# A change to a kernel

A Trainium2 kernel in raw Bass. Each change is traced through the code before it is run; then its result is given, and at the end why.

## The inputs

From the reference program:

~~~python
D_MODEL = 1024
BATCH = 1
SEQ = 512
DEPTH = 2
CHUNK = 64
MEM_LEN = 256
EPS = 1e-6
NEG_INF = -1e30
A_Q_HEADS = 8
A_KV_HEADS = 2
A_HEAD_DIM = 64
A_WINDOW = 128
A_WIN_CHUNKS = A_WINDOW // CHUNK
A_WIDTH = A_Q_HEADS * A_HEAD_DIM
B_HEADS = 4
B_KEY_DIM = 128
B_VAL_DIM = 128
B_WIDTH = B_HEADS * B_VAL_DIM
ROT_BASE = 10000.0
C_WIDTH = D_MODEL
C_CONV = 3
X_HEADS = 4
X_HEAD_DIM = D_MODEL // X_HEADS
EVEN_SPLITS = (A_WIDTH,
               A_KV_HEADS * A_HEAD_DIM,
               A_KV_HEADS * A_HEAD_DIM,
               A_WIDTH,
               B_HEADS * B_KEY_DIM,
               B_HEADS * B_KEY_DIM,
               B_WIDTH,
               B_WIDTH)
EVEN_IN = sum(EVEN_SPLITS)
EVEN_SPLIT_POINTS = tuple(int(p) for p in np.cumsum(EVEN_SPLITS)[:-1])
MIX_WIDTH = A_WIDTH + B_WIDTH
ODD_IN = 4 * C_WIDTH
N_EVEN = (DEPTH + 1) // 2
N_ODD = DEPTH // 2
DEPTH_2 = 1
POOL_WINDOWS = (2, 4, 8, 16)
POOL_GROUPS = 4
POOL_GROUP_DIM = D_MODEL // 8
MLA_HEADS = 8
def setup_inputs(seed=0):
    out = dict(first_inputs(seed))
    for name, value in second_inputs(seed + 1).items():
        if name != "x":
            out[name + "_2"] = value
    return out
def setup_inputs(seed=0):
    import zlib
    import numpy as np
    out = dict(_drawn_inputs(seed))
    spreads = {}
    factors = {'e_norm': 3.01,
     'e_sink': 64.0,
     'o_norm': 2.917,
     'o_conv_b': 3.846,
     'c_norm': 8.0,
     'c_mem_norm': 8.0,
     'gate_b_2': 6.28,
     'q_norm_g_2': 5.214,
     'kv_norm_g_2': 5.827,
     'mem_norm_g_2': 8.0,
     'b_router_group_2': 64.0,
     'b_router_expert_2': 31.384,
     'pool_scale_2': 8.0,
     'ffn_norm_g_2': 4.813}
    for name, (base, spread) in spreads.items():
        noise = np.random.default_rng([zlib.crc32(name.encode()), seed]).standard_normal(out[name].shape)
        drawn = base * np.exp(spread * noise) if base else spread * noise
        out[name] = __import__('jax').numpy.asarray(drawn.astype(out[name].dtype))
    for name, factor in factors.items():
        out[name] = (out[name] * factor).astype(out[name].dtype)
    return out
~~~

## The kernel

This version passes the check below. Parts that the changes do not touch are left out, as marked.

~~~python
from contextlib import ExitStack
import numpy as np
import concourse.bass as bass
from concourse import mybir
F32 = mybir.dt.float32
F32R = mybir.dt.float32r
I32 = mybir.dt.int32
ALU = mybir.AluOpType
ACT = mybir.ActivationFunctionType
AX = mybir.AxisListType
P = 128
T = 512
TT = T // P
D = 1024
KT = D // P
# ... lines 16 to 21 left out
BANKS = 4
# ... lines 23 to 54 left out
UNIT0, ACC0, RELEASE = {}, {}, []
_u = _a = _used = 0
for _name, _n, _accs, _ends in STREAM:
    UNIT0[_name], ACC0[_name] = _u, _a
# ... lines 59 to 82 left out
def build(nc, stream, x_in, mem_in, mem2_in, vectors, tables, decay, window, causal, pool_edge, positions, ident_in,
          router_w, router_b, iota_in, slot_in, before_in, w_gu, w_dn, out):
    ctx = ExitStack()
    with ctx:
        def sb(name, shape, dt=F32):
            return ctx.enter_context(nc.sbuf_tensor(name, shape, dt))
        def sem(name):
            return ctx.enter_context(nc.semaphore(name))
        X = sb("X", [P, KT, T])
        xa_hi = sb("xa_hi", [P, KT, T], F32R)
        xa_lo = sb("xa_lo", [P, KT, T], F32R)
        yb_hi = sb("yb_hi", [P, KT, T], F32R)
# ... lines 95 to 99 left out
        RB = sb("RB", [P, T])
# ... lines 101 to 132 left out
        G = ps("G", [P, BANKS, T])
        S = ps("S", [P, 2, T])
        TR = ps("TR", [P, T])
        O = ps("O", [P, T])
        def V(name, j):
            return vec[:, VECTORS[name][0] + j:VECTORS[name][0] + j + 1]
        def A(lo, *shape):
            n = int(np.prod(shape))
            v = arena[:, lo:lo + n]
# ... lines 142 to 152 left out
        full = sem("acc_full")
        evac = sem("acc_evacuated")
# ... lines 155 to 163 left out
        gate_done = sem("gate_done")
        y_ready = sem("y_ready")
# ... lines 166 to 169 left out
        s_exp = sem("score_exp")
        s_norm = sem("score_norm")
        t_full = sem("prob_t")
        pt_ready = sem("prob_t_ready")
        o_full = sem("o_full")
        o_free = sem("o_free")
        dve_order = sem("dve_order")
        sd_ready = sem("decayed_ready")
        sd_full = sem("decay_scores")
# ... lines 179 to 184 stand in the diff
        mem_land = [sem(f"mem_landed{i}") for i in range(3)]
        decay_land = sem("decay_landed")
        mla_land = sem("mla_tables_landed")
        edge_land = sem("edge_landed")
        pos_land = sem("positions_landed")
        consts = sem("consts")
        fm_root = sem("first_root")
        fm_mid = sem("second_sum_scaled")
# ... lines 193 to 242 left out
        YB = {}
        n = 0
        for name, k in (("swa", 4), ("ret", 4), ("conv", 8), ("pooled", 4), ("merged", 8)):
            YB[name] = n
# ... lines 247 to 249 left out
        for name, k in (("swa", 4), ("ret", 4), ("conv", 8), ("pooled", 4), ("y_pool", 4), ("merged", 8)):
# ... lines 251 to 254 left out
        for name, k in (("swa", 16), ("x0", 8), ("x1", 8), ("mla", 32), ("x2", 8)):
            SU[name] = n
            n += k
        GB = {}
        n = 0
        for name, k in (("ag", 4), ("bg", 4), ("conv", 8), ("mla", 8), ("pool", 8), ("mem", 8)):
            GB[name] = n
# ... lines 262 to 267 left out
        swaP, swaPT = A(6144, 2, T), A(7168, 2, T)
        decayT = A(1024, 4, T)
        retSD = A(6144, 4, T)
        ret_root, ret_rinv = A(3072, T), A(3584, T)
        e_gs, e_y32, e_gl = A(8192, 2, T), A(9216, 2, T), A(10240, 2, T)
# ... lines 273 to 309 left out
        before = A(10624, P)
# ... lines 311 to 313 left out
        tok_hi = xa_hi[:, :, :].rearrange("p (t a) c -> p t (a c)", t=TT)
        tok_lo = xa_lo[:, :, :].rearrange("p (t a) c -> p t (a c)", t=TT)
        sel = yb_hi[:, 0:4, :].rearrange("p a b -> p (a b)")[:, 0:TT * 2 * P].rearrange("p (t s) -> p t s", t=TT)
        wsel = U[:, 6:8, :].rearrange("p a b -> p (a b)").rearrange("p (t s) -> p t s", t=TT)
        sel_t = [yb_hi[:, 4 + i, :] for i in range(2)]
# ... lines 319 to 323 left out
        silu_g = [RB[:, 0:2 * P], RB[:, 2 * P:4 * P]]
        pair_bank = (O, TR)
        def at(u):
            return u % 4
        def score(u, lo, hi):
            first = ACC0["e_ag"] + u // TT if u < SU["x0"] else 0
            return S[:, at(u), lo:hi] if at(u) < 2 else G[:, (first + at(u)) % BANKS, lo:hi]
        def prob(probs, u, lo, hi):
            return probs[:, at(u), lo:hi] if at(u) < 2 else sq[:, at(u) - 2, lo:hi]
# ... lines 333 to 339 stand in the diff
        @block.sync
        def _(sp):
            sp.dma_start(vec[:, :], vectors).then_inc(vec_land, 16)
            sp.dma_start(w_ring[:, 0, :], stream[0]).then_inc(landed[0], 16)
            for f in range(KT):
                sp.dma_start(X[:, f, :], x_in[:, f, :]).then_inc(x_land[f], 16)
            sp.dma_start(ident[:, :], ident_in).then_inc(boot, 16)
            sp.dma_start(cosT, tables[0]).then_inc(boot, 16)
# ... lines 348 to 359 left out
            sp.wait_ge(y_ready, YB["merged"] + KT)
# ... lines 361 to 364 left out
            sp.wait_ge(full, ACC0["w_out"] + KT)
# ... lines 366 to 407 left out
        def _(act):
            act.wait_ge(consts, 2)
            state = {"high": 0}
            def highs_through(n):
                while state["high"] <= min(n, UNITS_PADDED - 1):
                    m = state["high"]
                    act.wait_ge(landed[m % RING], 16 * (m // RING + 1))
                    if m >= RING:
                        kind, value = RELEASE[m - RING]
                        act.wait_ge(full if kind == "full" else used, value)
                    nc.scalar.activation(hi_ring[:, m % RING, :], w_ring[:, m % RING, :], ACT.Copy).then_inc(high, 1)
                    state["high"] += 1
            def unit_done(name, i):
                highs_through(UNIT0[name] + i + RING)
# ... lines 422 to 431 left out
            def norm_root(name, width):
                i, _, _, n, w, _ = NB[name]
                act.wait_ge(col_full, i + 1)
                nc.scalar.activation(root[:, 0:w // P], O[:, 0:w // P], ACT.Sqrt, bias=eps[:, :],
# ... lines 436 to 454 left out
            def high_of(ready, src, dst):
                act.wait_ge(*ready)
                nc.scalar.activation(dst, src, ACT.Copy).then_inc(y_high, 1)
            def gate(acc, g, logits, result, func, bias=0.0):
                act.wait_ge(evac, acc + 1)
                nc.scalar.activation(result[:, g % 2, :], logits[:, g % 2, :], func, bias=bias).then_inc(gate_done, 1)
            act.wait_ge(vec_land, 16)
            for f in range(KT):
                norm_tile("e", f, X[:, f, :], V("e_norm", f), xa_hi[:, f, :], (x_land[f], 16))
# ... lines 464 to 466 left out
            for name, k in (("e_aq", 4), ("e_ak", 1), ("e_bq", 4), ("e_bk", 4), ("e_av", 1), ("e_bv", 4)):
                for i in range(k):
                    unit_done(name, i)
            def swa_exp(u):
                t = u % TT
                exps(u, 2, P if t == 0 else 2 * P, 64 ** -0.5, swaP, sink=True)
            def swa_copy(u):
                w = 256 if u % TT == 0 else 512
                copy_t(u, swaPT[:, u % 2, 0:w], w)
            for u in range(3):
# ... lines 477 to 484 stand in the diff
                if u == 14:
# ... lines 486 to 491 stand in the diff
                act.wait_ge(rsum, h + 1)
                nc.scalar.activation(ret_root, ret_sums(h), ACT.Sqrt, bias=eps[:, :], scale=1.0 / P).then_inc(rroot, 1)
            def ret_high(h):
                high_of((y_ready, YB["ret"] + h + 1), e_y32[:, h % 2, :], yb_hi[:, 4 + h, :])
# ... lines 496 to 509 stand in the diff
                for f in range(KT):
                    norm_tile(name, f, raw[:, f, :], V(gain, f), mem_hi[:, f, :], (landed_sem, 16))
                unit_done(beside, 0)
                unit_done(beside, 1)
                norm_root(name, D)
                unit_done(beside, 2)
                act.wait_ge(rb_ready, NB[name][0] + 1)
            def residual(stage, norm, gain, split=True):
                for f in range(KT):
                    unit_done(stage, f)
                    norm_tile(norm, f, X[:, f, :], V(gain, f) if gain else None, xa_hi[:, f, :],
                              (evac, ACC0[stage] + f + 1))
            mem_norm("m0", Umem, mem_land[0], "m_norm0", "e_out")
            residual("e_out", "c0", "c_norm0")
            def cross(i, norm):
# ... lines 525 to 534 left out
                for u in range(8):
                    hp, t = divmod(u, TT)
# ... lines 537 to 539 left out
                    if u >= 4:
                        high_of((o_full, OB[f"x{i}"] + u - 3), x_o(u - 4), yb_hi[:, u - 4, :])
                for j in range(4, KT):
                    high_of((o_full, OB[f"x{i}"] + j + 1), x_o(j), yb_hi[:, j, :])
# ... lines 544 to 548 left out
            for f in range(KT):
                for i in range(4):
                    unit_done("conv", 4 * f + i)
                gate(ACC0["conv"] + 4 * f + 3, GB["conv"] + f, c_gl, c_gs, ACT.Silu)
                high_of((y_ready, YB["conv"] + f + 1), c_y32[:, f % 2, :], yb_hi[:, f, :])
# ... lines 554 to 559 left out
            for f in range(KT):
                unit_done("o1", f)
                act.wait_ge(evac, ACC0["o1"] + f + 1)
                nc.scalar.activation(xa_hi[:, f, :], X[:, f, :], ACT.Identity,
# ... lines 564 to 572 left out
            nc.scalar.activation(root[:, :], O[:, 0:4], ACT.Sqrt, bias=eps[:, :], scale=1.0 / D).then_inc(fm_root, 1)
# ... lines 574 to 576 left out
            for j in range(2):
                norm_tile("kvd", j, U[:, 3 + j, :], V("kv_norm", j), lat_hi[:, 3 + j, :],
                          (evac, ACC0["kvd"] + j + 1))
# ... lines 580 to 585 left out
            for j in range(3):
                unit_done("qd", j)
                norm_tile("qd", j, U[:, j, :], V("q_norm", j), lat_hi[:, j, :], (evac, ACC0["qd"] + j + 1))
            base = SU["mla"]
            for half in range(2):
                for name, k in ((f"uv{half}", 1), (f"uk{half}", 1), (f"uq{half}", 3)):
# ... lines 592 to 650 left out
            act.wait_ge(full, ACC0["g_mem"] + 16)
# ... lines 652 to 663 left out
            for i in range(2 * TT):
                act.wait_ge(tm_full, i + 1)
                t, c = divmod(i, 2)
                nc.scalar.activation(tok_hi[:, t, c * T:(c + 1) * T], G[:, i % BANKS, :], ACT.Copy).then_inc(tm_hi, 1)
# ... lines 668 to 709 left out
        def _(dve):
# ... lines 711 to 713 left out
            def note(ins):
                ins.then_inc(dve_order, 1)
                state["n"] += 1
            def settle():
                dve.wait_ge(dve_order, state["n"])
            def do(ins):
                note(ins)
                settle()
            def norm_tile(name, f, src, gain, hi, lo):
                i, base, sbase, n, w, split = NB[name]
                if split:
                    dve.wait_ge(xhi, sbase + f + 1)
                    nc.vector.scalar_tensor_tensor(lo, src, gain, hi, ALU.mult, ALU.subtract).then_inc(xlo, 1)
# ... lines 727 to 753 left out
            def take(a):
                dve.wait_ge(full, a + 1)
            def scaled(a, dst, by, w=T):
                take(a)
                nc.vector.tensor_tensor(dst, G[:, a % BANKS, 0:w], by, ALU.mult).then_inc(evac, 1)
            def by_token(a, dst, col):
                take(a)
                nc.vector.tensor_scalar(dst, G[:, a % BANKS, 0:T], col, None, ALU.mult).then_inc(evac, 1)
            def rotate_pair(a, heads, cos, sin):
# ... lines 763 to 766 left out
                nc.vector.tensor_tensor(rot4[:, 3, :], pB, cos, ALU.mult).then_inc(evac, 1)
                settle()
                dve.wait_ge(evac, a + 1)
                for e in range(2):
                    r = slice(64 * e, 64 * e + 64)
                    note(nc.vector.tensor_tensor(heads[0:64, e, :], rot4[r, 0, :], rot4[r, 1, :], ALU.subtract))
                    ins = nc.vector.tensor_tensor(heads[64:P, e, :], rot4[r, 2, :], rot4[r, 3, :], ALU.add)
                    if e == 0:
                        note(ins)
                ins.then_inc(evac, 1)
                settle()
                dve.wait_ge(evac, a + 2)
            def rotate_swapped(a, b, dst, cos, sin):
                take(b)
                note(nc.vector.tensor_tensor(sq[:, 0, :], G[:, a % BANKS, :], cos, ALU.mult))
                do(nc.vector.tensor_tensor(sq[:, 1, :], G[:, b % BANKS, :], sin, ALU.mult))
                do(nc.vector.tensor_tensor(dst, sq[:, 0, :], sq[:, 1, :], ALU.add))
            def maxima(u, heads, width, scale, mask=None, mask_at=0, sink=None):
                dve.wait_ge(s_full, u + 1)
                s = score(u, 0, heads * width).rearrange("p (h w) -> p h w", h=heads)
                if mask is not None:
                    for h in range(heads):
                        part = score(u, h * width + mask_at, (h + 1) * width)
                        note(nc.vector.tensor_tensor(part, part, mask, ALU.add))
                    settle()
# ... lines 792 to 795 left out
                else:
                    do(nc.vector.scalar_tensor_tensor(mx[:, at(u), 0:heads], mx[:, at(u), 0:heads], scale, sink,
                                                      ALU.mult, ALU.max))
                    note(nc.vector.tensor_scalar(nb[:, at(u), 0:heads], mx[:, at(u), 0:heads], -1.0, None, ALU.mult))
                    nc.vector.tensor_tensor(snk[:, at(u), 0:heads], sink, mx[:, at(u), 0:heads],
                                            ALU.subtract).then_inc(s_max, 1)
                    settle()
            def normalise(u, heads, width, probs, sink=False):
# ... lines 804 to 807 left out
                do(nc.vector.reciprocal(rcp[:, at(u), 0:heads], den[:, at(u), 0:heads]))
                for h in range(heads):
                    part = prob(probs, u, h * width, (h + 1) * width)
                    ins = nc.vector.tensor_scalar(part, part, rcp[:, at(u), h:h + 1], None, ALU.mult)
                    if h < heads - 1:
                        note(ins)
                ins.then_inc(s_norm, 1)
            yl = {"high": 0, "low": 0}
            def low_of(src, hi, lo, signal):
                yl["high"] += 1
                dve.wait_ge(y_high, yl["high"])
                nc.vector.tensor_tensor(lo, src, hi, ALU.subtract).then_inc(signal, 1)
# ... lines 820 to 822 left out
            for f in range(KT):
                norm_tile("e", f, X[:, f, :], V("e_norm", f), xa_hi[:, f, :], xa_lo[:, f, :])
            dve.wait_ge(boot, 64)
            norm_end("e", rc, RB)
            note(nc.vector.tensor_tensor(cosT, cosT, RB[:, :], ALU.mult))
            do(nc.vector.tensor_tensor(sinT, sinT, RB[:, :], ALU.mult))
            for j in range(4):
                scaled(ACC0["e_aq"] + j, aq[:, j, :], RB[:, :])
# ... lines 831 to 833 left out
            note(nc.vector.tensor_tensor(ak[0:64, 0, :], G[0:64, a % BANKS, :], RB[0:64, :], ALU.mult))
            nc.vector.tensor_tensor(ak[64:P, 1, :], G[64:P, a % BANKS, :], RB[64:P, :], ALU.mult).then_inc(evac, 1)
# ... lines 836 to 841 left out
            for t in range(TT):
                for h in range(2):
                    d = slice(64 * h, 64 * h + 64)
                    ins = nc.vector.tensor_scalar(av[:, t, h, d], G[:, a % BANKS, t * P + 64 * h:t * P + 64 * h + 64],
                                                  rc[:, t:t + 1], None, ALU.mult)
                    if (t, h) != (TT - 1, 1):
                        note(ins)
            ins.then_inc(evac, 1)
            for t in range(TT):
                by_token(ACC0["e_bv"] + t, bv[:, t, :], rc[:, t:t + 1])
            def swa_max(u):
                j, t = divmod(u, TT)
                sink = vec[:, VECTORS["sink"][0] + 2 * j:VECTORS["sink"][0] + 2 * j + 2]
                w = P if t == 0 else 2 * P
                maxima(u, 2, w, 64 ** -0.5, swa_m[:, 256 - w:256], 0, sink)
            def swa_low(j):
# ... lines 858 to 905 stand in the diff
                for f in range(KT):
                    norm_tile(name, f, raw[:, f, :], V(gain, f), mem_hi[:, f, :], mem_lo[:, f, :])
            def residual(stage, norm, gain, beside=None, also=None):
                tiles = 0
                for f in range(KT):
                    if beside and f == 2:
                        norm_cols(beside, rcm)
                    a = ACC0[stage] + f
                    take(a)
                    nc.vector.tensor_tensor(X[:, f, :], X[:, f, :], G[:, a % BANKS, :], ALU.add).then_inc(evac, 1)
# ... lines 916 to 919 left out
                    while tiles < (f if not beside or f >= 3 else 0) or f == KT - 1 and tiles < KT:
                        g = tiles
                        norm_tile(norm, g, X[:, g, :], V(gain, g) if gain else None, xa_hi[:, g, :], xa_lo[:, g, :])
# ... lines 923 to 925 left out
            residual("e_out", "c0", "c_norm0", beside="m0")
            def cross(i, norm):
                for j in range(KT):
                    scaled(ACC0[f"k{i}"] + j, xk[:, j, :], RBm[:, :], MEM)
                    if j == 0:
                        norm_end(norm, rc, RB)
# ... lines 932 to 934 left out
                for j in range(KT):
                    scaled(ACC0[f"q{i}"] + j, U[:, j, :], RB[:, :])
# ... lines 937 to 941 left out
                for u in range(8):
# ... lines 943 to 945 left out
                    if u >= 5:
                        low_of(x_o(u - 5), yb_hi[:, u - 5, :], yb_lo[:, u - 5, :], o_free)
                for j in range(3, KT):
                    low_of(x_o(j), yb_hi[:, j, :], yb_lo[:, j, :], o_free)
            cross(0, "c0")
            residual("o0", "o", "o_norm")
            norm_end("o", rc, RB)
            do(nc.vector.memset(c_z[:, 0:2], 0.0))
            for f in range(KT):
                a = ACC0["conv"] + 4 * f
                scaled(a, c_gb, RB[:, :])
                scaled(a + 1, c_gc, RB[:, :])
                scaled(a + 2, c_u, RB[:, :])
                dve.wait_ge(evac, a + 3)
# ... lines 960 to 964 left out
                g = GB["conv"] + f
                scaled(a + 3, c_gl[:, g % 2, :], RB[:, :])
                dve.wait_ge(gate_done, g + 1)
                nc.vector.tensor_tensor(c_y32[:, f % 2, :], c_cv, c_gs[:, g % 2, :], ALU.mult).then_inc(y_ready, 1)
                low_of(c_y32[:, f % 2, :], yb_hi[:, f, :], yb_lo[:, f, :], y_low)
# ... lines 970 to 974 left out
            for f in range(KT):
                take(ACC0["o1"] + f)
                nc.vector.tensor_tensor(X[:, f, :], X[:, f, :], G[:, (ACC0["o1"] + f) % BANKS, :],
                                        ALU.add).then_inc(evac, 1)
                dve.wait_ge(xhi, split0 + f + 1)
                nc.vector.scalar_tensor_tensor(xa_lo[:, f, :], X[:, f, :], fm_gain[:, f:f + 1], xa_hi[:, f, :],
# ... lines 981 to 1028 left out
            nc.vector.tensor_copy(RBf, O[:, :]).then_inc(rb_ready, 1)
# ... lines 1030 to 1042 left out
            nc.vector.tensor_copy(krope[0:64, 0, :], b_tmp[0:64, :]).then_inc(evac, 1)
            nc.vector.tensor_copy(krope[64:P, 1, :], b_tmp[64:P, :]).then_inc(evac, 1)
            dve.wait_ge(evac, a + 2)
# ... lines 1046 to 1053 left out
            for half in range(2):
                if half:
                    dve.wait_ge(o_full, 24 + 4)
# ... lines 1057 to 1072 left out
                for e in range(2):
                    a = ACC0[f"uq{half}"] + 4 + 2 * e
                    take(a + 1)
                    nc.vector.tensor_tensor(sq[:, 0, :], G[:, a % BANKS, :], cosq, ALU.mult).then_inc(evac, 1)
                    do(nc.vector.tensor_tensor(sq[:, 1, :], G[:, (a + 1) % BANKS, :], sinq, ALU.mult))
                    dve.wait_ge(evac, a + 1)
                    nc.vector.tensor_tensor(qrope[:, e, :], sq[:, 0, :], sq[:, 1, :], ALU.add).then_inc(evac, 1)
                    dve.wait_ge(evac, a + 2)
# ... lines 1081 to 1094 left out
            for f in range(KT):
# ... lines 1096 to 1098 left out
                dve.wait_ge(gate_done, g + 1)
                take(a + 1)
                nc.vector.tensor_tensor(U[:, f, :], G[:, (a + 1) % BANKS, :], b_gs[:, g % 2, :],
                                        ALU.mult).then_inc(evac, 1)
# ... lines 1103 to 1109 left out
            for g in range(4):
                a = ACC0["pool"] + g
                scaled(a, pu[:, 16:16 + T], RB[:, :])
                dve.wait_ge(evac, a + 1)
# ... lines 1114 to 1123 left out
                nc.vector.tensor_tensor(y[:, 0:16], y[:, 0:16], pu[:, 16:32], ALU.subtract).then_inc(y_ready, 1)
# ... lines 1125 to 1129 left out
            for g in range(4):
                a = ACC0["pool_w"] + g
                take(a)
                nc.vector.tensor_scalar(p_y32[:, g % 2, :], G[:, a % BANKS, :], V("pool_scale", g), None,
                                        ALU.mult).then_inc(evac, 1)
                low_of(p_y32[:, g % 2, :], yb_hi[:, 4 + g, :], yb_lo[:, 4 + g, :], y_low)
            def branch(stage, g0, last=False):
                for f in range(0, KT, 2):
# ... lines 1138 to 1140 left out
                    for e in range(2):
                        dve.wait_ge(gate_done, g0 + f + e + 1)
                        take(a + 2 + e)
                        nc.vector.tensor_tensor(b_tmp, G[:, (a + 2 + e) % BANKS, :], b_gs[:, (g0 + f + e) % 2, :],
                                                ALU.mult).then_inc(evac, 1)
                        dve.wait_ge(evac, a + 3 + e)
                        ins = nc.vector.tensor_tensor(U[:, f + e, :], U[:, f + e, :], b_tmp, ALU.add)
                        if last:
                            ins.then_inc(y_ready, 1)
                            dve.wait_ge(y_ready, YB["merged"] + f + e + 1)
# ... lines 1151 to 1172 left out
            def router_input(f):
                dve.wait_ge(evac, ACC0["w_out"] + f + 1)
# ... lines 1175 to 1211 left out
            for f in range(KT):
                nc.vector.tensor_tensor(U[:, f, :], U[:, f, :], RB[:, :], ALU.mult).then_inc(h2_ready, 1)
# ... lines 1214 to 1255 left out
            def gathered(it):
                for b in range(2, 4):
                    dve.wait_ge(ga_full, it * 4 + (b + 1))
                    nc.vector.tensor_copy(xg[:, 2 * b:2 * b + 2, :], G[:, b, :].rearrange("p (a b) -> p a b", b=2 * P)
# ... lines 1260 to 1265 left out
            def quad(it, r, before=True, more=True):
# ... lines 1267 to 1270 left out
                def results(p):
                    for c in range(2 * p, 2 * p + 2):
                        dve.wait_ge(ys_h, it * 4 + (c + 1))
                        nc.vector.scalar_tensor_tensor(ys_lo[:, c, :], G[:, c, :], wslot[:, p:p + 1],
# ... lines 1275 to 1278 left out
                for p in range(2):
                    dve.wait_ge(st_full, it * 2 + (p + 1))
                    nc.vector.tensor_scalar(sel_t[p], G[:, 2 + p, :], 0.0, None, ALU.is_gt).then_inc(st_ready, 1)
                    nc.vector.tensor_reduce(wslot[:, p:p + 1], G[:, 2 + p, :], AX.X, ALU.add).then_inc(ws_ready, 1)
# ... lines 1283 to 1311 left out
            norm_end("f2", rc, RB)
            for f in range(KT):
                nc.vector.scalar_tensor_tensor(U[:, f, :], X[:, f, :], V("final2", f), RB[:, :], ALU.mult,
                                               ALU.mult).then_inc(fin, 1)
        @block.tensor
        def _(pe):
# ... lines 1318 to 1320 left out
            def three(out_ap, n, cols, hi, lo, first, last, weights_move=False):
                wh, wl = hi_ring[:, n % RING, cols], lo_ring[:, n % RING, cols]
                for i, (w, x) in enumerate(((wh, hi), (wh, lo), (wl, hi))):
                    a, b = (x, w) if weights_move else (w, x)
                    ins = mm(out_ap, a, b, start=first and i == 0, stop=last and i == 2)
                return ins
            def bank_free(a):
                if a >= BANKS:
                    pe.wait_ge(evac, a - BANKS + 1)
            def unit_ready(n):
                pe.wait_ge(low, n + 1)
            def tile(name, i, hi, lo, w=T, acc=None, k0=0, k=KT, part=0, ready=None):
                n = UNIT0[name] + i
                a = ACC0[name] + i if acc is None else acc
                unit_ready(n)
                bank_free(a)
                for kk in range(k):
                    if ready:
                        pe.wait_ge(*ready(kk))
                    b = part * k + kk
# ... lines 1341 to 1346 stand in the diff
                    bank_free(a + t)
                per = k // units
                for i in range(units):
                    n = UNIT0[name] + i
                    unit_ready(n)
                    for t in range(tiles):
                        for q in range(per):
                            kk = i * per + q
                            ins = three(G[:, (a + t) % BANKS, :], n, slice(q * T, (q + 1) * T),
                                        hi[:, k0 + kk, t * P:(t + 1) * P], lo[:, k0 + kk, t * P:(t + 1) * P],
                                        kk == 0, kk == k - 1, True)
                        if i == units - 1:
                            ins.then_inc(full, 1)
                    if i < units - 1:
                        ins.then_inc(used, 1)
            def norm_cols(name):
                i, base, _, n, w, _ = NB[name]
                pe.wait_ge(ssq, base + n)
                for t in range(w // P):
                    ins = mm(O[:, t:t + 1], sumsq[:, t * P:(t + 1) * P], ones[:, 0:1], start=True, stop=True)
# ... lines 1367 to 1374 left out
            def low_ready(name):
                sbase = NB[name][2]
                return lambda kk: (xlo, sbase + kk + 1)
            def transposed(u, probs, blocks):
                pe.wait_ge(s_norm, u + 1)
                if u >= 1:
                    pe.wait_ge(pt_ready, u)
                for b in range(blocks):
                    ins = nc.tensor.transpose(TR[:, b * P:(b + 1) * P], prob(probs, u, b * P, (b + 1) * P),
                                              ident[:, :])
                ins.then_inc(t_full, 1)
# ... lines 1386 to 1389 left out
            tile("e_aq", 0, xa_hi, xa_lo, ready=r)
            norm_cols("e")
            pe.wait_ge(boot, 64)
            tile("e_aq", 1, xa_hi, xa_lo)
            norm_bc("e")
            for j in range(2, 4):
                tile("e_aq", j, xa_hi, xa_lo)
            tile("e_ak", 0, xa_hi, xa_lo)
            for name in ("e_bq", "e_bk"):
                for j in range(4):
                    tile(name, j, xa_hi, xa_lo)
            n, a = UNIT0["e_av"], ACC0["e_av"]
            unit_ready(n)
            bank_free(a)
            for t in range(TT):
                for kk in range(KT):
                    ins = three(G[:, a % BANKS, t * P:(t + 1) * P], n, slice(kk * P, (kk + 1) * P),
                                xa_hi[:, kk, t * P:(t + 1) * P], xa_lo[:, kk, t * P:(t + 1) * P],
                                kk == 0, kk == KT - 1, True)
            ins.then_inc(full, 1)
            wide("e_bv", 4, TT, xa_hi, xa_lo)
            def swa_scores(u):
                j, t = divmod(u, TT)
# ... lines 1413 to 1419 left out
            def swa_values(u):
                j, t = divmod(u, TT)
                pe.wait_ge(pt_ready, u + 1)
                if t == 0 and j:
                    pe.wait_ge(y_ready, j)
                kts = [0] if t == 0 else [0, 1]
                for h in range(2):
                    for kt in kts:
                        b = h * len(kts) + kt
                        ins = mm(O[:, t * P:(t + 1) * P], av[:, max(0, t - 1) + kt, h, :],
# ... lines 1430 to 1445 stand in the diff
                w = T - jt * P
                if m >= 2:
                    pe.wait_ge(sd_ready, m - 1)
# ... lines 1449 to 1467 stand in the diff
                    ins = mm(ret_o(h)[:, jt * P:T], bv[:, jt, h * P:(h + 1) * P], retSD[:, m % 4, 0:T - jt * P],
                             start=jt == 0, stop=jt == TT - 1)
                    if jt == TT - 1:
# ... lines 1471 to 1481 stand in the diff
                    if beside and f == 3:
                        norm_bc(beside)
            project("e_out", yb_hi, yb_lo, YL["swa"], y_low, beside="m0")
            def cross(i, norm_name):
                for j in range(KT):
                    tile(f"k{i}", j, mem_hi, mem_lo, MEM)
                    if j == 0:
                        norm_cols(norm_name)
# ... lines 1490 to 1493 left out
                for j in range(KT):
                    tile(f"q{i}", j, xa_hi, xa_lo)
                pe.wait_ge(evac, ACC0[f"q{i}"] + KT)
# ... lines 1497 to 1499 left out
                def scores(u):
                    hp, t = divmod(u, TT)
# ... lines 1502 to 1508 left out
                def values(j):
                    hp, h = divmod(j // 2, 2)
# ... lines 1511 to 1516 left out
                    ins.then_inc(o_full, 1)
# ... lines 1518 to 1528 left out
            project("o0", yb_hi, yb_lo, 0, o_free)
            tile("conv", 0, xa_hi, xa_lo, ready=low_ready("o"))
            norm_cols("o")
            tile("conv", 1, xa_hi, xa_lo)
            norm_bc("o")
            for i in range(2, 32):
                tile("conv", i, xa_hi, xa_lo)
            project("o_out", yb_hi, yb_lo, YL["conv"], y_low, beside="m1")
            cross(1, "c1")
            project("o1", yb_hi, yb_lo, 8, o_free)
            tile("kvd", 0, xa_hi, xa_lo, ready=low_ready("fm"))
            i, tile0 = NB["fm"][0], NB["fm"][1]
            pe.wait_ge(ssq, tile0 + 2 * KT)
            for e, total in enumerate((sumsq[:, :], sumsq_f)):
                for t in range(TT):
                    ins = mm(O[:, 4 * e + t:4 * e + t + 1], total[:, t * P:(t + 1) * P], ones[:, 0:1],
                             start=True, stop=True)
            ins.then_inc(col_full, 1)
            tile("kvd", 1, xa_hi, xa_lo)
            pe.wait_ge(diag, i + 1)
            mm(TR[:, :], ones[:, :], sq[:, 0, :], start=True, stop=True)
            mm(O[:, :], ones[:, :], diag_f, start=True, stop=True).then_inc(bc_full, 1)
            for j in range(2):
                tile("kr", j, xa_hi, xa_lo)
            pe.wait_ge(rb_ready, i + 1)
            norm_cols("kvd")
            tile("qd", 0, xa_hi, xa_lo)
            norm_bc("kvd")
            for j in range(1, 3):
                tile("qd", j, xa_hi, xa_lo)
            base = SU["mla"]
            pe.wait_ge(rb_ready, NB["kvd"][0] + 1)
            for half in range(2):
                wide(f"uv{half}", 1, TT, lat_hi, lat_lo, 3, 2)
                if half == 0:
                    norm_cols("qd")
                for j in range(4):
                    tile(f"uk{half}", 0, lat_hi, lat_lo, acc=ACC0[f"uk{half}"] + j, k0=3, k=2, part=j)
                if half == 0:
                    norm_bc("qd")
                for j in range(8):
# ... lines 1570 to 1581 left out
                    ins.then_inc(full, 1)
                pe.wait_ge(evac, ACC0[f"uq{half}"] + 8)
# ... lines 1584 to 1593 left out
                for u in range(16 * half, 16 * half + 16):
# ... lines 1595 to 1597 left out
                    if u % TT == TT - 1:
# ... lines 1599 to 1605 left out
                        ins.then_inc(o_full, 1)
# ... lines 1607 to 1632 left out
            pe.wait_ge(evac, ACC0["xq"] + 4)
# ... lines 1634 to 1645 left out
            for u in range(8):
# ... lines 1647 to 1650 left out
                if t == TT - 1:
                    pe.wait_ge(pt_ready, base + u + 1)
                    for h in range(2):
# ... lines 1654 to 1659 left out
                        ins.then_inc(o_full, 1)
            branch("g_mem", 0, lambda kk: (o_free, 24 + kk + 1))
            def router(kk):
                pe.wait_ge(rt_in, kk + 1)
# ... lines 1664 to 1685 left out
            for i in range(2 * TT):
                t, c = divmod(i, 2)
                if i >= BANKS:
                    pe.wait_ge(tm_lo, i - BANKS + 1)
# ... lines 1690 to 1791 left out
def lay_out_stream(i):
# ... lines 1793 to 1795 left out
    aq, ak, av, ag, bq, bk, bv, bg = split(i["e_w_in"][0], (512, 128, 128, 512, 512, 512, 512, 512))
# ... lines 1797 to 1820 left out
    for half in range(2):
# ... lines 1822 to 1922 left out
~~~

## The check

Each version is built for the chip and then run in the instruction-level simulator with its race detector on. The run must end, and the outputs must be finite and agree with the reference within bounds. A version can fail by a data race, a semaphore race, a deadlock, NaN or inf, wrong values, a read of memory that it has not written, or a refusal by the build. The simulator fills memory that was never written with NaN and refuses most reads of bytes that still belong to an earlier tile.

## Change 1, to the kernel above

~~~diff
--- before.py
+++ after.py
@@ -179,6 +179,7 @@
         rsq = sem("ret_square")
         rsum = sem("ret_sum")
         rroot = sem("ret_root")
+        gated = sem("ret_gated")
         vec_land = sem("vectors_landed")
         boot = sem("boot_loads")
         x_land = [sem(f"x_landed{f}") for f in range(KT)]
@@ -333,7 +334,7 @@
         def ret_o(h):
             return O[:, :] if h % 2 == 0 else TR[:, :]
         def ret_sums(h):
-            return G[:, (ACC0["e_bg"] + h + 2) % BANKS, :]
+            return G[:, 2 if h < 3 else 1, :]
         def x_o(j):
             return O[:, :] if j < 4 or j % 2 == 0 else TR[:, :]
         block = ctx.enter_context(nc.Block())
@@ -477,8 +478,6 @@
                 swa_exp(u)
             for u in range(16):
                 j, t = divmod(u, TT)
-                if t == 0 and j:
-                    high_of((y_ready, YB["swa"] + j), e_y32[:, (j - 1) % 2, :], yb_hi[:, j - 1, :])
                 swa_copy(u)
                 if u + 3 < 16:
                     swa_exp(u + 3)
@@ -486,6 +485,9 @@
                     act.dma_start(decayT, decay).then_inc(decay_land, 16)
                 if t == 0:
                     unit_done("e_ag", j)
+                if t == 1 and j:
+                    high_of((y_ready, YB["swa"] + j), e_y32[:, (j - 1) % 2, :], yb_hi[:, j - 1, :])
+                if t == 2:
                     gate(ACC0["e_ag"] + j, GB["ag"] + j, e_gl, e_gs, ACT.Silu)
             high_of((y_ready, YB["swa"] + 4), e_y32[:, 1, :], yb_hi[:, 3, :])
             def ret_finish(h):
@@ -496,14 +498,15 @@
             for h in range(4):
                 unit_done("e_bg", h)
                 gate(ACC0["e_bg"] + h, GB["bg"] + h, e_gl, e_gs, ACT.Silu)
+                if h > 1:
+                    ret_high(h - 2)
                 if h:
                     ret_finish(h - 1)
                 act.wait_ge(o_full, 4 + h + 1)
                 if h == 3:
                     act.dma_start(Umem, mem_in).then_inc(mem_land[0], 16)
                 nc.scalar.activation(sq[:, 0, :], ret_o(h), ACT.Square).then_inc(rsq, 1)
-                if h:
-                    ret_high(h - 1)
+            ret_high(2)
             ret_finish(3)
             ret_high(3)
             def mem_norm(name, raw, landed_sem, gain, beside):
@@ -858,48 +861,61 @@
                 low_of(e_y32[:, j % 2, :], yb_hi[:, j, :], yb_lo[:, j, :], y_low)
             for u in range(3):
                 swa_max(u)
+            def swa_y(j):
+                g = GB["ag"] + j
+                dve.wait_ge(gate_done, g + 1)
+                dve.wait_ge(o_full, j + 1)
+                nc.vector.tensor_tensor(e_y32[:, j % 2, :], O[:, :], e_gs[:, g % 2, :], ALU.mult).then_inc(y_ready, 1)
             for u in range(16):
                 j, t = divmod(u, TT)
                 normalise(u, 2, P if t == 0 else 2 * P, swaP, sink=True)
+                if t == 0 and j:
+                    swa_y(j - 1)
                 if u + 3 < 16:
                     swa_max(u + 3)
-                g = GB["ag"] + j
                 if t == 0:
-                    scaled(ACC0["e_ag"] + j, e_gl[:, g % 2, :], RB[:, :])
-                    if j:
-                        swa_low(j - 1)
-                if t == TT - 1:
-                    dve.wait_ge(gate_done, g + 1)
-                    dve.wait_ge(o_full, j + 1)
-                    nc.vector.tensor_tensor(e_y32[:, j % 2, :], O[:, :], e_gs[:, g % 2, :],
-                                            ALU.mult).then_inc(y_ready, 1)
+                    scaled(ACC0["e_ag"] + j, e_gl[:, (GB["ag"] + j) % 2, :], RB[:, :])
+                if t == 2 and j:
+                    swa_low(j - 1)
+            swa_y(3)
             swa_low(3)
             dve.wait_ge(decay_land, 16)
+            def ret_gate(h):
+                g = GB["bg"] + h
+                dve.wait_ge(gate_done, g + 1)
+                dve.wait_ge(o_full, 4 + h + 1)
+                nc.vector.tensor_tensor(e_y32[:, h % 2, :], ret_o(h), e_gs[:, g % 2, :], ALU.mult).then_inc(gated, 1)
+            def ret_inverse(h, half):
+                r = slice(half * (T // 2), (half + 1) * (T // 2))
+                dve.wait_ge(rroot, h + 1)
+                note(nc.vector.reciprocal(ret_rinv[:, r], ret_root[:, r]))
             def ret_y(h):
-                g = GB["bg"] + h
-                dve.wait_ge(rroot, h + 1)
-                do(nc.vector.reciprocal(ret_rinv, ret_root))
-                do(nc.vector.tensor_tensor(e_y32[:, h % 2, :], ret_o(h), ret_rinv, ALU.mult))
-                dve.wait_ge(gate_done, g + 1)
-                nc.vector.tensor_tensor(e_y32[:, h % 2, :], e_y32[:, h % 2, :], e_gs[:, g % 2, :],
-                                        ALU.mult).then_inc(y_ready, 1)
+                settle()
+                dve.wait_ge(gated, h + 1)
+                nc.vector.tensor_tensor(e_y32[:, h % 2, :], e_y32[:, h % 2, :], ret_rinv, ALU.mult).then_inc(y_ready, 1)
             def ret_low(h):
                 low_of(e_y32[:, h % 2, :], yb_hi[:, 4 + h, :], yb_lo[:, 4 + h, :], y_low)
-            n = 0
             for h in range(4):
                 g = GB["bg"] + h
                 scaled(ACC0["e_bg"] + h, e_gl[:, g % 2, :], RB[:, :])
                 for jt in range(TT):
-                    w = T - jt * P
+                    n, w = TT * h + jt, T - jt * P
                     dve.wait_ge(sd_full, n + 1)
                     nc.vector.tensor_tensor(retSD[:, n % 4, 0:w], S[:, n % 2, 0:w], decayT[:, h, 0:w],
                                             ALU.mult).then_inc(sd_ready, 1)
-                    n += 1
-                if h > 1:
-                    ret_low(h - 2)
-                if h:
-                    ret_y(h - 1)
+                    if jt == 0 and h:
+                        ret_gate(h - 1)
+                    if jt == 1 and h > 1:
+                        ret_y(h - 2)
+                    if jt == 2 and h > 1:
+                        ret_low(h - 2)
+                    if jt >= 2 and h:
+                        ret_inverse(h - 1, jt - 2)
+            ret_y(2)
+            ret_gate(3)
             ret_low(2)
+            for half in range(2):
+                ret_inverse(3, half)
             ret_y(3)
             ret_low(3)
             def mem_tiles(name, raw, gain):
@@ -1341,6 +1357,16 @@
                     ins = three(G[:, a % BANKS, 0:w], n, slice(b * P, (b + 1) * P), hi[:, k0 + kk, 0:w],
                                 lo[:, k0 + kk, 0:w], kk == 0, kk == k - 1)
                 ins.then_inc(full, 1)
+            def piece(name, i, hi, lo, ks):
+                n, a = UNIT0[name] + i, ACC0[name] + i
+                if ks[0] == 0:
+                    unit_ready(n)
+                    bank_free(a)
+                for kk in ks:
+                    ins = three(G[:, a % BANKS, :], n, slice(kk * P, (kk + 1) * P), hi[:, kk, :], lo[:, kk, :],
+                                kk == 0, kk == KT - 1)
+                if ks[-1] == KT - 1:
+                    ins.then_inc(full, 1)
             def wide(name, units, tiles, hi, lo, k0=0, k=KT):
                 a = ACC0[name]
                 for t in range(tiles):
@@ -1430,16 +1456,18 @@
                                  swaPT[:, u % 2, b * P:(b + 1) * P], start=b == 0, stop=b == 2 * len(kts) - 1)
                 if t == TT - 1:
                     ins.then_inc(o_full, 1)
-            pe.wait_ge(evac, ACC0["e_bv"] + 4)
             pe.wait_ge(rb_ready, 1)
             for u in range(4):
+                pe.wait_ge(evac, ACC0["e_bv"] + u + 1)
                 swa_scores(u)
+            tile("e_ag", 0, xa_hi, xa_lo)
             for u in range(16):
-                if u % TT == 0:
-                    tile("e_ag", u // TT, xa_hi, xa_lo)
-                transposed(u, swaP, 2 if u % TT == 0 else 4)
+                j, t = divmod(u, TT)
+                transposed(u, swaP, 2 if t == 0 else 4)
                 if u + 4 < 16:
                     swa_scores(u + 4)
+                gates, i = ("e_ag", j + 1) if j < 3 else ("e_bg", 0)
+                piece(gates, i, xa_hi, xa_lo, range(2 * t, 2 * t + 2))
                 swa_values(u)
             def ret_scores(m):
                 h, jt = divmod(m, TT)
@@ -1449,19 +1477,19 @@
                 mm(S[:, m % 2, 0:w], bk[:, h, jt * P:(jt + 1) * P], bq[:, h, jt * P:T], start=True,
                    stop=True).then_inc(sd_full, 1)
             def ret_sum(h):
-                bank_free(ACC0["e_bg"] + h + 2)
+                pe.wait_ge(evac, ACC0["e_bg"] + (1 if h < 3 else 4))
+                if 0 < h < 3:
+                    pe.wait_ge(rroot, h)
                 pe.wait_ge(rsq, h + 1)
                 mm(ret_sums(h), ones[:, :], sq[:, 0, :], start=True, stop=True).then_inc(rsum, 1)
             pe.wait_ge(s_exp, 16)
             ret_scores(0)
             ret_scores(1)
             for h in range(4):
-                if h > 1:
-                    pe.wait_ge(rroot, h - 1)
-                tile("e_bg", h, xa_hi, xa_lo)
-                if h:
-                    ret_sum(h - 1)
-                pe.wait_ge(y_ready, (4, 4, 5, 6)[h])
+                if h < 2:
+                    pe.wait_ge(y_ready, 4)
+                else:
+                    pe.wait_ge(gated, h - 1)
                 for jt in range(TT):
                     m = 4 * h + jt
                     pe.wait_ge(sd_ready, m + 1)
@@ -1471,11 +1499,24 @@
                         ins.then_inc(o_full, 1)
                     if m + 2 < 16:
                         ret_scores(m + 2)
+                    if h < 3:
+                        piece("e_bg", h + 1, xa_hi, xa_lo, range(2 * jt, 2 * jt + 2))
+                    if jt == 0 and h:
+                        ret_sum(h - 1)
             ret_sum(3)
             def project(stage, hi, lo, base=None, sems=None, beside=None):
+                if stage == "e_out":
+                    pe.wait_ge(rroot, 3)
+                    for ks in (range(KT - 1), range(KT - 1, KT)):
+                        for f in range(2):
+                            if f == 0:
+                                pe.wait_ge(sems, base + ks[-1] + 1)
+                            piece(stage, f, hi, lo, ks)
                 for f in range(KT):
-                    if stage == "e_out" and f in (0, 1):
-                        pe.wait_ge(rroot, f + 3)
+                    if stage == "e_out" and f < 2:
+                        continue
+                    if stage == "e_out" and f == 3:
+                        pe.wait_ge(rroot, 4)
                     tile(stage, f, hi, lo, ready=(lambda kk: (sems, base + kk + 1)) if f == 0 else None)
                     if beside and f == 2:
                         norm_cols(beside)
~~~

### Trace

1. Hunks in order.
- H1: new semaphore `gated`.
- H2: `ret_sums(h)` becomes G bank 2 for h<3, bank 1 for h=3.
- H3, H4 (ACT, swa): `high_of` moves to t==1, `gate` to t==2; e_y32, yb_hi, e_gl, e_gs, y_ready, evac, gate_done.
- H5 (ACT, ret): `ret_high(h-2)` before `ret_finish(h-1)`; `ret_high(2)` after the loop.
- H6 (DVE): `swa_y(j-1)` at t==0, `swa_low` at t==2; new `ret_gate`, `ret_inverse`, `ret_y`; e_y32, O/TR, ret_root, ret_rinv, gated, rroot.
- H7 (PE): `piece`, a tile split over k; G, low, evac, full.
- H8 (PE, swa): per-u evac wait; e_ag 1..3 and e_bg 0 as pieces.
- H9 (PE, ret): new `ret_sum` waits, `gated` wait.
- H10 (PE): e_bg pieces; e_out 0 and 1 as pieces; rroot 3 and 4.

2. Banks. STREAM is left out. From the PE order the accumulators are aq 4, ak 1, bq 4, bk 4, av 1, bv 4. That gives e_bv=14, e_ag=A=18, e_bg=B=22, e_out=26 if no extras exist. With A%4=2: e_ag uses banks 2,3,0,1, e_bg 2,3,0,1, e_out 2,3,0,1. The old rroot waits agree with e_out following e_bg directly: old sums(2) sat on bank (B+4)%4, the bank of e_out 0. Scores with at=2,3 sit on banks (A+j+2)%4 and (A+j+3)%4.

3. Do the swa pieces collide with score banks?
- Group j=0 scores u=2,3 use banks 0,1. The e_ag1 pieces use bank 3.
- During group j, `swa_scores(u+4)` at t=2,3 write banks A+j+3 and A+j+4. The piece writes A+j+1, and e_ag j holds A+j.
- At t=3 the score bank equals the bank of e_ag j, which DVE `scaled` read at its step 4j. PE `transposed(4j+3)` waited s_norm 4j+4, incremented by a later DVE instruction. Closed.
- For j≥1, the piece bank A+j+1 last held score 4(j-1)+2. `transposed(4j-2)` waited s_norm for that score, after its exp. `bank_free(A+j+1)` waits evac A+j-2, raised by `scaled` of e_ag j-3 or earlier. Closed.
- e_bg0 (bank 2) during j=3: live scores 14 and 15 use banks (21+2)%4=3 and 0, and e_ag3 uses bank 1. Bank 2 held score 11 (20+3=23 gives bank 3; score 10 gives bank 2), finished by `transposed(10)`. No overlap.

4. Per-u evac wait. e_bv 0..3 use banks 2,3,0,1. Score 2 (bank 0) waits evac 17, which frees e_bv2. Score 3 (bank 1) waits 18, which frees e_bv3. Scores 0 and 1 go to S, and evac 15 covers aq and ak. `tile("e_ag",0)` on bank 2 waits evac 15. All matched.

5. Does swa deadlock?
- DVE at u=4j runs `normalise(4j)`, then `swa_y(j-1)`, which needs gate j-1 (ACT u=4j-2) and o_full j (PE values 4j-1, needing copy 4j-1). Both are earlier.
- PE values(4j) waits y_ready j, raised after normalise(4j).
- ACT exp(4j+3), issued at ACT u=4j, needs `swa_max(4j+3)` after `swa_y`, whose needs ACT has already issued.
- DVE `scaled(A+j)` needs `full` from the piece at PE u=4j-1, before values(4j-1).
- ACT's t==2 gate waits evac A+j+1 from DVE u=4j.
- `unit_done("e_ag",j)` at ACT u=4j copies highs through unit+RING. The release it needs is full of e_ag j, done at PE 4j-1. PE needs the unit of e_ag j+1 at u=4j, already copied if RING≥2. RING and the `low` producer are left out.
No cycle appears in the printed lines.

6. swa slot reuse.
- e_y32 slot j%2 is written at DVE 4j+4. The previous reader `swa_low(j-2)` at 4j-2 waited y_high and finished before later settles.
- e_gl slot rewrite at 4j follows `swa_y(j-1)`'s gate_done wait.
- e_gs rewrite by gate j (ACT 4j+2) follows `high_of` at 4j-3, which waited y_ready for swa_y(j-2), the reader.
- `low_of` order still equals `high_of` order: swa 0..3, then ret 0..3.

7. Ret banks.
- Piece e_bg1 (bank 3) follows `s_exp` 16, which covers score 14. e_bg2 uses bank 0, e_bg3 bank 1.
- sums 0..2 on bank 2 wait evac B+1 (e_bg0 read). sums 1 and 2 wait rroot h, so the earlier Sqrt has read the bank.
- sums 3 on bank 1 waits evac B+4.
- e_out0 (bank 2) waits rroot 3, e_out1 uses bank 3, e_out2 bank 0, and e_out3 (bank 1) waits rroot 4. Each sum bank is released.
- e_out0 and e_out1 keep groups open in different banks, so `first_mm` does not interfere.

8. Do `ret_gate` and Square read the same bank at once? `ret_gate(h)` on DVE reads `ret_o(h)` after `gate_done` g+1 and `o_full` 4+h+1. ACT issues `gate(h)`, then `ret_high(h-2)`, `ret_finish(h-1)`, waits `o_full` 4+h+1, and runs Square on `ret_o(h)`. DVE's waits cover the gate, which precedes Square, and nothing makes DVE wait on `rsq`.
- h=0: Square(0) starts at o_full 5. DVE `ret_gate(0)` runs at h=1, jt=0, after `scaled(B+1)`, which waits full of e_bg1. That piece is issued after the o_full matmul, with no dependence on rsq, since `ret_sum(0)` comes later. Both engines can read O together.
- h=3: `ret_gate(3)` follows `ret_y(2)`, whose inverse waited only rroot 3, which precedes Square(3). TR is read by both, unordered.
The old `ret_y` waited `rroot` h+1, which followed Square through rsq and rsum; that ordering left with the removed block. The Trainium skill, "PSUM — Partial Sum Buffer", states that a ScalarE read and a VectorE read of one bank and quadrant at once raise `PSUM_COLLISION`. This is an unordered bank conflict.

9. Overwrite of `ret_o(h)` at PE h+2 waits gated h+1 for DVE. For ACT, `ret_sum(h)` at PE h+1 waited rsq h+1. Head 1 on TR follows the swa copies through y_ready 4. Ordered.

10. ret_root and ret_rinv.
- Sqrt(h-1) rewrites ret_root after `ret_high(h-2)`, which waits y_ready from `ret_y(h-2)`. That instruction settled after both halves of inverse(h-2). After the loop, `ret_high(2)` precedes `ret_finish(3)`.
- Sqrt(1) at ACT h=2 follows `ret_high(0)`. Closed.
- `ret_inverse(h-1,0)` at jt=2 overwrites rinv read by `ret_y(h-2)`. `ret_low(h-2)` between them waits y_high, which follows y_ready. Same for `ret_low(2)` before inverse(3).
- `ret_gate(h)` writes the e_y32 slot last read by `ret_low(h-2)`; the `settle()` in `ret_y(h-1)` or the `o_full` wait, behind `sd_ready` 4h+4 on PE, lies between them. This is a write after a read on one engine.

11. Ret deadlock. DVE h, jt=2 needs rroot h, hence `ret_sum(h-1)` at PE h, jt=0, which needs sd_ready 4h+1 and gated h-1, both earlier. ACT `ret_high(h-2)` needs `ret_y` at DVE h, jt=1, whose scores were issued at PE h-1. No cycle.

12. Forecast. Counts, banks and values trace correctly; gate times inverse is the same product reordered. The one open fault is step 8: `ret_gate(0)` and Square(0) read bank O from two engines with no ordering on any schedule. A data race of the PSUM bank-conflict kind is expected, first at head 0. A pass would need the detector to ignore read-against-read.

Verdict before the run: it fails with a data race (chance of passing: 30 in 100).

### Result

The version failed with a data race.

~~~text
PsumBankConflict: PSUM bank conflict (core 0): DVE READ(O) and the earlier Activation READ(O) both use PSUM bank 7, partitions 0-31, and nothing orders them: the earlier instruction is Activation instruction #118 and engine DVE is only synchronized with Activation instructions through #117.
Prior Instruction I-1004 : ACT Activation wait:S[o_full]>=5 out=[dt.float32@sq_set:[[1024, 128], [1, 512]]] in=[dt.float32@O_set:[[512, 128], [1, 512]], 0, 1, 0] func=ActivationFunctionType.Square  update:S[ret_square]++1
Current Instruction I-3141 : DVE TensorTensor wait:S[o_full]>=5 out=[dt.float32@arena_set+9216:[[11264, 128], [1, 512]]] in=[dt.float32@O_set:[[512, 128], [1, 512]], dt.float32@arena_set+8192:[[11264, 128], [1, 512]]] op=AluOpType.mult  update:S[ret_gated]++1
~~~

## Trying a fix

Step 8 already found this. `ret_gate(0)` (I-3141) and Square(0) (I-1004, Activation #118) both read O, PSUM bank 7, after `o_full` 5, while DVE is ordered only through #117. The repair makes every `ret_gate(h)` wait for `rsq` h+1; that also covers TR and head 3.

~~~diff
--- before.py
+++ after.py
@@ -885,4 +885,5 @@
                 dve.wait_ge(gate_done, g + 1)
                 dve.wait_ge(o_full, 4 + h + 1)
+                dve.wait_ge(rsq, h + 1)
                 nc.vector.tensor_tensor(e_y32[:, h % 2, :], ret_o(h), e_gs[:, g % 2, :], ALU.mult).then_inc(gated, 1)
             def ret_inverse(h, half):
~~~

Square(h) now completes before DVE reads its bank, for all four heads. The new risk is a deadlock. Before Square(h), ACT needs `ret_y(h-2)`, issued on DVE before `ret_gate(h)`, and `ret_sum(h-1)`, whose `sd_ready` and `rroot` needs are also earlier, so no cycle appears. The `rsq` increments come from ACT in order. A second fault in the left-out lines or in the split e_out pieces remains possible, but the printed waits trace closed. Chance of passing: 85 in 100.

The patched version passed the check.

The pass confirms that the `rsq` wait cures the conflict for all four heads and brings no deadlock; the patched version was not run on a chip. It gives up the overlap of `ret_gate(h)` with Square(h). The kept `o_full` wait adds no order, since Square(h) itself waited for `o_full` 4 + h + 1. The change otherwise stands whole, and the printed code shows no second place to mend.

## Why change 1 failed

The rule is in the Trainium skill, "PSUM — Partial Sum Buffer": two engines on one bank and quadrant at once collide, reads against reads included. Before the change the chain through `rsq`, `rsum` and `rroot` kept the two readers of `ret_o(h)` apart.

On a chip that page gives status 1004 and wrong read data when such reads overlap; whether these two overlap in time was not run.

The trace in hindsight. Step 8 decided it, naming the pair, head 0 and the lost `rroot` ordering. The result settles step 12's doubt: the detector counts read against read.

In step 3 the aside "Bank 2 held score 11" is wrong, and the step corrects it to score 10 on the spot. In step 10 the `settle()` in `ret_y(h-1)` lies between `ret_low(h-2)` and `ret_gate(h)` only for h=3; `ret_gate(2)` is issued before `ret_y(1)`, so that `settle()` does not cover h=2 and the step's other ground, the `o_full` wait behind `sd_ready`, is the one left.

Steps 2, 3, 4 and 7 rested on accumulator numbers inferred without STREAM, step 5 on the left-out RING. The patched version's simulator pass, with these lines unchanged, agrees with them.

To carry over. When an engine's access to PSUM is moved or loses a wait, list every other engine's access to the same bank and quadrant, reads included, and check that a semaphore chain still orders them. Two readers on different engines that wait for the same producer's semaphore are not ordered against each other by that wait.
